# Differential attention: order of the work-bank uses inside a step, and of the ScalarE softmax and evacuations

A Trainium2 kernel in raw Bass, reviewed for correctness before it was run.

## The reference

~~~python
import math
import jax, jax.numpy as jnp
from jax import lax
import numpy as np
D_MODEL = 1024
BATCH = 1
SEQ = 128
DEPTH = 2
DEC_BATCH = 1
DEC_SEQ = 1024
PAST_LEN = 128
GRID_W = 64
N_MIXERS = 2
N_DIFF_LAYERS = (DEPTH + 1) // 2
N_GQA_LAYERS = DEPTH // 2
DIFF_HEADS = 8
DIFF_HEAD_DIM = 64
DIFF_WIDTH = DIFF_HEADS * 2 * DIFF_HEAD_DIM
GQA_HEADS = 16
GQA_KV_HEADS = 4
GQA_GROUP = GQA_HEADS // GQA_KV_HEADS
GQA_HEAD_DIM = 64
GQA_Q_WIDTH = GQA_HEADS * GQA_HEAD_DIM
GQA_KV_WIDTH = GQA_KV_HEADS * GQA_HEAD_DIM
ROPE_DIM = 64
ROPE_THETA = 10000.0
D_FF = 2816
CONV_WIDTH = 3
Q_BLOCK = 128
NORM_EPS = 1e-6
N_MOD = 6
kernel_name = "hybrid_diffattn_gqa_convffn_dit_step"
def rms_norm(x, w):
    xf = x.astype(jnp.float32)
    y = xf * lax.rsqrt(jnp.mean(xf * xf, axis=-1, keepdims=True) + NORM_EPS)
    return (y * w.astype(jnp.float32)).astype(x.dtype)
def axial_rope_tables(n_tokens, dtype):
    n_rows = n_tokens // GRID_W
    row, col = jnp.meshgrid(jnp.arange(n_rows, dtype=jnp.float32),
                            jnp.arange(GRID_W, dtype=jnp.float32), indexing="ij")
    row, col = row.reshape(-1), col.reshape(-1)
    axis_dim = ROPE_DIM // 2
    inv_freq = ROPE_THETA ** (-jnp.arange(0, axis_dim, 2, dtype=jnp.float32) / axis_dim)
    ang_r = row[:, None] * inv_freq
    ang_c = col[:, None] * inv_freq
    ang = jnp.concatenate([ang_r, ang_r, ang_c, ang_c], axis=-1)
    return jnp.cos(ang).astype(dtype), jnp.sin(ang).astype(dtype)
def rotate_half_axial(x):
    a = ROPE_DIM // 2
    h = a // 2
    xr, xc = x[..., :a], x[..., a:]
    rh = lambda u: jnp.concatenate([-u[..., h:], u[..., :h]], axis=-1)
    return jnp.concatenate([rh(xr), rh(xc)], axis=-1)
def apply_rope(x, cos, sin):
    return x * cos + rotate_half_axial(x) * sin
def sweep_query_blocks(block_fn, q):
    *lead, s, d = q.shape
    nb = s // Q_BLOCK
    qb = jnp.moveaxis(q.reshape(*lead, nb, Q_BLOCK, d), -3, 0)
    out = lax.map(block_fn, qb)
    out = jnp.moveaxis(out, 0, -3)
    return out.reshape(*out.shape[:-3], s, out.shape[-1])
def diff_qkv(h, w_qkv, rope):
    b, s, _ = h.shape
    q, k, v = jnp.split(h @ w_qkv, 3, axis=-1)
    heads = lambda t: t.reshape(b, s, DIFF_HEADS, 2 * DIFF_HEAD_DIM).transpose(0, 2, 1, 3)
    q, k, v = heads(q), heads(k), heads(v)
    if rope is not None:
        cos, sin = rope
        def rot(t):
            t5 = t.reshape(b, DIFF_HEADS, s, 2, DIFF_HEAD_DIM)
            return apply_rope(t5, cos[:, None], sin[:, None]).reshape(t.shape)
        q, k = rot(q), rot(k)
    return q, k, v
def diff_attend(q, k, v, lam_params, lam_init, subln_w):
    lp = lam_params.astype(jnp.float32)
    lam = jnp.exp(jnp.sum(lp[0] * lp[1])) - jnp.exp(jnp.sum(lp[2] * lp[3])) + lam_init
    k1, k2 = k[..., :DIFF_HEAD_DIM], k[..., DIFF_HEAD_DIM:]
    scale = DIFF_HEAD_DIM ** -0.5
    def block(qb):
        q1, q2 = qb[..., :DIFF_HEAD_DIM], qb[..., DIFF_HEAD_DIM:]
        p1 = jax.nn.softmax(jnp.einsum("bhqd,bhkd->bhqk", q1, k1).astype(jnp.float32) * scale, axis=-1)
        p2 = jax.nn.softmax(jnp.einsum("bhqd,bhkd->bhqk", q2, k2).astype(jnp.float32) * scale, axis=-1)
        a = (p1 - lam * p2).astype(v.dtype)
        return jnp.einsum("bhqk,bhkd->bhqd", a, v)
    o = sweep_query_blocks(block, q)
    o = rms_norm(o, subln_w) * (1.0 - lam_init)
    b, nh, s, dv = o.shape
    return o.transpose(0, 2, 1, 3).reshape(b, s, nh * dv)
def gqa_qkv(h, w_qkv, q_norm_w, k_norm_w, rope):
    b, s, _ = h.shape
    qkv = h @ w_qkv
    q = qkv[..., :GQA_Q_WIDTH].reshape(b, s, GQA_KV_HEADS, GQA_GROUP, GQA_HEAD_DIM).transpose(0, 2, 3, 1, 4)
    k = qkv[..., GQA_Q_WIDTH:GQA_Q_WIDTH + GQA_KV_WIDTH].reshape(b, s, GQA_KV_HEADS, GQA_HEAD_DIM).transpose(0, 2, 1, 3)
    v = qkv[..., GQA_Q_WIDTH + GQA_KV_WIDTH:].reshape(b, s, GQA_KV_HEADS, GQA_HEAD_DIM).transpose(0, 2, 1, 3)
    q, k = rms_norm(q, q_norm_w), rms_norm(k, k_norm_w)
    if rope is not None:
        cos, sin = rope
        q, k = apply_rope(q, cos, sin), apply_rope(k, cos, sin)
    return q, k, v
def gqa_attend(q, k, v):
    scale = GQA_HEAD_DIM ** -0.5
    def block(qb):
        p = jax.nn.softmax(jnp.einsum("bhgqd,bhkd->bhgqk", qb, k).astype(jnp.float32) * scale, axis=-1)
        return jnp.einsum("bhgqk,bhkd->bhgqd", p.astype(v.dtype), v)
    o = sweep_query_blocks(block, q)
    b, hk, g, s, d = o.shape
    return o.transpose(0, 3, 1, 2, 4).reshape(b, s, hk * g * d)
def conv_ffn(h, w_up, conv_w, conv_b, w_down):
    u = h @ w_up
    s = u.shape[1]
    up = jnp.pad(u, ((0, 0), (1, 1), (0, 0)))
    u = up[:, :s] * conv_w[0] + up[:, 1:s + 1] * conv_w[1] + up[:, 2:s + 2] * conv_w[2] + conv_b
    g, val = jnp.split(u, 2, axis=-1)
    return (jax.nn.silu(g) * val) @ w_down
def adaln_params(cond, mod_w, mod_b):
    m = jax.nn.silu(cond) @ mod_w + mod_b
    return jnp.split(m[:, None, :], N_MOD, axis=-1)
def modulate(x, norm_w, shift, scale):
    return rms_norm(x, norm_w) * (1.0 + scale) + shift
def lambda_init(layer_idx):
    return 0.8 - 0.6 * math.exp(-0.3 * layer_idx)
def setup_inputs(seed: int = 0) -> dict:
    key = jax.random.key(seed)
    ks = jax.random.split(key, 25)
    nrm = lambda k, shape: jax.random.normal(k, shape, jnp.float32)
    dh2 = 2 * DIFF_HEAD_DIM
    return {
        "x_prompt": nrm(ks[0], (BATCH, SEQ, D_MODEL)),
        "x_sample": nrm(ks[1], (DEC_BATCH, DEC_SEQ, D_MODEL)),
        "cache_k_diff": nrm(ks[2], (DEC_BATCH, N_DIFF_LAYERS, DIFF_HEADS, PAST_LEN, dh2)),
        "cache_v_diff": nrm(ks[3], (DEC_BATCH, N_DIFF_LAYERS, DIFF_HEADS, PAST_LEN, dh2)),
        "cache_k_gqa": nrm(ks[4], (DEC_BATCH, N_GQA_LAYERS, GQA_KV_HEADS, PAST_LEN, GQA_HEAD_DIM)),
        "cache_v_gqa": nrm(ks[5], (DEC_BATCH, N_GQA_LAYERS, GQA_KV_HEADS, PAST_LEN, GQA_HEAD_DIM)),
        "c": nrm(ks[6], (DEC_BATCH, D_MODEL)),
        "c_ctx": nrm(ks[7], (D_MODEL,)),
        "mod_w": nrm(ks[8], (DEPTH, D_MODEL, N_MOD * D_MODEL)) * D_MODEL ** -0.5,
        "mod_b": nrm(ks[9], (DEPTH, N_MOD * D_MODEL)) * 0.02,
        "norm_attn": 1.0 + 0.05 * nrm(ks[10], (DEPTH, D_MODEL)),
        "norm_ffn": 1.0 + 0.05 * nrm(ks[11], (DEPTH, D_MODEL)),
        "w_qkv_diff": nrm(ks[12], (N_DIFF_LAYERS, D_MODEL, 3 * DIFF_WIDTH)) * D_MODEL ** -0.5,
        "w_o_diff": nrm(ks[13], (N_DIFF_LAYERS, DIFF_WIDTH, D_MODEL)) * DIFF_WIDTH ** -0.5,
        "lambda_diff": 0.1 * nrm(ks[14], (N_DIFF_LAYERS, 4, DIFF_HEAD_DIM)),
        "subln_diff": 1.0 + 0.05 * nrm(ks[15], (N_DIFF_LAYERS, dh2)),
        "w_qkv_gqa": nrm(ks[16], (N_GQA_LAYERS, D_MODEL, GQA_Q_WIDTH + 2 * GQA_KV_WIDTH)) * D_MODEL ** -0.5,
        "w_o_gqa": nrm(ks[17], (N_GQA_LAYERS, GQA_Q_WIDTH, D_MODEL)) * GQA_Q_WIDTH ** -0.5,
        "q_norm_gqa": 1.0 + 0.05 * nrm(ks[18], (N_GQA_LAYERS, GQA_HEAD_DIM)),
        "k_norm_gqa": 1.0 + 0.05 * nrm(ks[19], (N_GQA_LAYERS, GQA_HEAD_DIM)),
        "w_up": nrm(ks[20], (DEPTH, D_MODEL, 2 * D_FF)) * D_MODEL ** -0.5,
        "conv_w": nrm(ks[21], (DEPTH, CONV_WIDTH, 2 * D_FF)) * CONV_WIDTH ** -0.5,
        "conv_b": nrm(ks[22], (DEPTH, 2 * D_FF)) * 0.02,
        "w_down": nrm(ks[23], (DEPTH, D_FF, D_MODEL)) * D_FF ** -0.5,
        "final_norm": 1.0 + 0.05 * nrm(ks[24], (D_MODEL,)),
    }
def reference(x_prompt, x_sample, cache_k_diff, cache_v_diff, cache_k_gqa, cache_v_gqa, c, c_ctx,
              mod_w, mod_b, norm_attn, norm_ffn, w_qkv_diff, w_o_diff, lambda_diff, subln_diff,
              w_qkv_gqa, w_o_gqa, q_norm_gqa, k_norm_gqa, w_up, conv_w, conv_b, w_down, final_norm):
    def token_mixer(h, l, rope, ctx_kv):
        j = l // N_MIXERS
        if l % N_MIXERS == 0:
            q, k, v = diff_qkv(h, w_qkv_diff[j], rope)
            kk, vv = (k, v) if ctx_kv is None else (jnp.concatenate([ctx_kv[0], k], axis=2),
                                                     jnp.concatenate([ctx_kv[1], v], axis=2))
            o = diff_attend(q, kk, vv, lambda_diff[j], lambda_init(l), subln_diff[j])
            return o @ w_o_diff[j], k, v
        q, k, v = gqa_qkv(h, w_qkv_gqa[j], q_norm_gqa[j], k_norm_gqa[j], rope)
        kk, vv = (k, v) if ctx_kv is None else (jnp.concatenate([ctx_kv[0], k], axis=2),
                                                 jnp.concatenate([ctx_kv[1], v], axis=2))
        o = gqa_attend(q, kk, vv)
        return o @ w_o_gqa[j], k, v
    def layer(x, cond, l, rope, ctx_kv):
        sh_a, sc_a, g_a, sh_f, sc_f, g_f = adaln_params(cond, mod_w[l], mod_b[l])
        o, k, v = token_mixer(modulate(x, norm_attn[l], sh_a, sc_a), l, rope, ctx_kv)
        x = x + g_a * o
        f = conv_ffn(modulate(x, norm_ffn[l], sh_f, sc_f), w_up[l], conv_w[l], conv_b[l], w_down[l])
        return x + g_f * f, k, v
    xp = x_prompt
    kd, vd, kg, vg = [], [], [], []
    for l in range(DEPTH):
        xp, k, v = layer(xp, c_ctx[None, :], l, None, None)
        if l % N_MIXERS == 0:
            kd.append(k); vd.append(v)
        else:
            kg.append(k); vg.append(v)
    y_prompt = rms_norm(xp, final_norm)
    new_k_diff = jnp.stack(kd, axis=1)
    new_v_diff = jnp.stack(vd, axis=1)
    new_k_gqa = jnp.stack(kg, axis=1)
    new_v_gqa = jnp.stack(vg, axis=1)
    xs = x_sample
    rope = axial_rope_tables(xs.shape[1], xs.dtype)
    for l in range(DEPTH):
        j = l // N_MIXERS
        if l % N_MIXERS == 0:
            ctx_kv = (cache_k_diff[:, j], cache_v_diff[:, j])
        else:
            ctx_kv = (cache_k_gqa[:, j], cache_v_gqa[:, j])
        xs, _, _ = layer(xs, c, l, rope, ctx_kv)
    y_sample = rms_norm(xs, final_norm)
    return (y_prompt, y_sample, new_k_diff, new_v_diff, new_k_gqa, new_v_gqa)
_drawn_inputs = setup_inputs
def setup_inputs(seed=0):
    import zlib
    import numpy as np
    out = dict(_drawn_inputs(seed))
    spreads = {}
    factors = {'cache_k_gqa': 5.487, 'cache_v_gqa': 5.064, 'q_norm_gqa': 8.0, 'conv_b': 3.801}
    for name, (base, spread) in spreads.items():
        noise = np.random.default_rng([zlib.crc32(name.encode()), seed]).standard_normal(out[name].shape)
        drawn = base * np.exp(spread * noise) if base else spread * noise
        out[name] = __import__('jax').numpy.asarray(drawn.astype(out[name].dtype))
    for name, factor in factors.items():
        out[name] = (out[name] * factor).astype(out[name].dtype)
    return out
~~~

## The kernel before

This version passed the check below.

Parts that the change does not touch are left out, as marked.

~~~python
from collections import namedtuple
from contextlib import ExitStack
import numpy as np
import concourse.bass as bass
from concourse import mybir
F32 = mybir.dt.float32
F32R = mybir.dt.float32r
ALU = mybir.AluOpType
ACT = mybir.ActivationFunctionType
AX = mybir.AxisListType
P = 128
D = 1024
KC = D // P
NS = 1024
NP = 128
T = NS + NP
TT = T // P
NB = 384
NN = T // NB
PAST = 128
EPS = 1e-6
GRID_W = 64
HEADS = 8
DH = 64
SCALE = DH ** -0.5
KW = PAST + NS + NP
QT = NS // P
NKEY = PAST + NS
D_FF = 2816
FC = D_FF // P
GROUPS = FC // 2
PADT = NS + 1 + NP
WORK = 6
LAMBDA_INIT = 0.2
SH_A, SC_A, G_A, SH_F, SC_F, G_F = (KC * i for i in range(6))
NMOD = 6 * KC
# ... lines 37 to 45 left out
class Ring:
    def __init__(self, before, per_head, names, head):
        self.names = {n: i for i, n in enumerate(names)}
        assert len(self.names) == len(names)
        self.before, self.per_head, self.head = before, per_head, head
        self.index = 0 if head is None else head
# ... lines 52 to 83 left out
def build(nc, a):
# ... lines 85 to 87 left out
    with ctx:
        sb = lambda n, s, d=F32: ctx.enter_context(nc.sbuf_tensor(n, s, d))
        g.PS = ctx.enter_context(nc.psum_tensor("psum", [P, 8, 512], F32))
# ... lines 91 to 101 left out
        g.x_save = nc.dram_tensor("x_save", [P, KC, T], F32, kind="Internal").ap()
# ... lines 103 to 106 left out
        g.oh_save = nc.dram_tensor("oh_save", [HEADS, P, T], F32, kind="Internal").ap()
        g.ol_save = nc.dram_tensor("ol_save", [HEADS, P, T], F32, kind="Internal").ap()
        g.k_save = nc.dram_tensor("k_save", [2, P, 2, KW], F32, kind="Internal").ap()
        g.v_save = nc.dram_tensor("v_save", [2, P, (KW // P) * P], F32, kind="Internal").ap()
        with ExitStack() as s:
            g.x = s.enter_context(nc.sbuf_tensor("x_a", [P, KC, T], F32))
            phase_input(g)
            phase_norm(g, 0)
        for layer in range(2):
            with ExitStack() as s:
                (phase_diff_attention, phase_gqa_attention)[layer](g)
            with ExitStack() as s:
                g.x = s.enter_context(nc.sbuf_tensor(f"x_{layer}", [P, KC, T], F32))
# ... lines 120 to 122 left out
PC_C, PC_CTX, PC_NA, PC_NF, PC_FIN, PC_SUB, PC_QN, PC_KN = 0, 8, 16, 32, 48, 56, 57, 58
PC_MB = P
PC_CW = 2 * P
PC_CB = PC_CW + 2 * 3 * 2 * FC
def scope(g, name, sbufs, sems, shared=None, reused=False):
    s = ExitStack()
    held = {n: s.enter_context(g.nc.sbuf_tensor(f"{name}_{n}", shape, dt)) for n, (shape, dt) in sbufs.items()}
    for n in sems.split():
        if reused:
            held[n] = g.nc.alloc_semaphore(name=f"{name}_{n}")
        elif shared is None:
            held[n] = s.enter_context(g.nc.semaphore(f"{name}_{n}"))
        else:
            if n not in shared:
                shared[n] = g.stack.enter_context(g.nc.semaphore(n))
# ... lines 138 to 142 left out
def phase_input(g):
# ... lines 144 to 152 left out
    with stack, nc.Block() as block:
        @block.sync
        def _(sp):
            sp.wait_ge(b.zeroed, 1)
            R = b.rows
# ... lines 158 to 376 left out
OUT_DMAS = (1, 4)
# ... lines 378 to 395 left out
OUT_LOADS = 16 * 2 * (HEADS - 1)
# ... lines 397 to 400 left out
def store_output(g, pool, b, h, p, last, y, start):
    t0, n = PAIRS[p]
    pieces = 2 * (len(PAIRS) * h + p)
    cols = slice(t0 * P, (t0 + n) * P)
    y = y[:, 0:n * P]
# ... lines 406 to 423 left out
WO_ORDER = [(m, n) for m in range(KC - 2) for n in range(NN)] + [(m, n) for n in range(NN) for m in (KC - 2, KC - 1)]
DN_ORDER = [(m, n) for n in range(NN) for m in range(KC)]
WO_END = {m: max(i for i, (mm, _) in enumerate(WO_ORDER) if mm == m) + 1 for m in range(KC)}
# ... lines 427 to 510 left out
def phase_trunk(g, layer):
# ... lines 512 to 521 left out
    DN = KC * NN
# ... lines 523 to 905 left out
SWAP = 16 * 8
STACK = 16 * 4
# ... lines 908 to 915 left out
                eng.dma_start(dst[half * DH:(half + 1) * DH, m, :].bitcast(F32), src[m * DH:(m + 1) * DH, :].bitcast(F32)).then_inc(sem, 16)
def rotate_step(step, link, dve, x, lo_part, hi_part, off, width, cos, sin, rot=None):
    s = slice(off, off + NS)
    rot = lo_part[:, s].bitcast(F32) if rot is None else rot
    if step == 0:
        link(dve.tensor_tensor(x[:, s], x[:, s], cos[:, :], ALU.mult))
    elif step == 1:
        link(dve.tensor_tensor(rot, rot, sin[:, :], ALU.mult))
    elif step == 2:
        link(dve.tensor_tensor(x[:, s], x[:, s], rot, ALU.add))
    elif step == 3:
        link(dve.tensor_copy(hi_part[:, 0:width], x[:, 0:width]))
    else:
        link(dve.tensor_tensor(lo_part[:, 0:width], x[:, 0:width], hi_part[:, 0:width].bitcast(F32), ALU.subtract))
def rotate_and_split(link, dve, x, lo_part, hi_part, off, width, cos, sin, rot=None):
    for step in range(ROPE_STEPS):
        rotate_step(step, link, dve, x, lo_part, hi_part, off, width, cos, sin, rot)
ROPE_STEPS = 5
def scores(g, pe, b, m, t):
    spans = [(n, n * NB, NB) for n in range(NN)] if t < QT else [(0, NKEY, P)]
    for n, key, width in spans:
        for q in (b.qsh, b.qsl):
            last = pe.matmul(g.PS[:, 3 * m + n, 0:width], q[:, m, t * P:(t + 1) * P], b.ks[:, m, key:key + width],
                             start=q is b.qsh, stop=q is b.qsl)
    return last
def banks(g, m, t):
    return g.PS[:, 3 * m:3 * m + 3, 0:NB] if t < QT else g.PS[:, 3 * m, 0:P]
def like_banks(row, t):
    return row.rearrange("p (n t) -> p n t", n=NN) if t < QT else row[:, 0:P]
def keys(t):
    return NKEY if t < QT else P
TILES = QT + 1
STEPS = TILES + 1
def groups_of(t):
    return [(0, 3), (3, 3), (6, 3)] if t < QT else [(0, 1)]
PAIRS = [(0, 2), (2, 2), (4, 2), (6, 2), (8, 1)]
def transposes(g, pe, bank, row, c0, n):
    for c in range(n):
        last = pe.transpose(g.PS[:, bank, c * P:(c + 1) * P], row[:, (c0 + c) * P:(c0 + c + 1) * P], g.ident[:, :])
    return last
def value_chunk(t0, c):
    return c if t0 < QT else KW // P - 1
def phase_diff_attention(g):
    nc, a, PS = g.nc, g.a, g.PS
    w = chunks(a.w_qkv_diff[0])
    b, stack = scope(g, "da", {
        "cos": ([P, NS], F32), "sin": ([P, NS], F32),
        "q": ([P, T], F32), "k": ([P, KW], F32), "vt": ([P, T], F32),
        "nqh": ([P, 2, T], F32R), "nql": ([P, 2, T], F32R), "nkh": ([P, 2, KW], F32R), "nkl": ([P, 2, KW], F32R),
        "rk": ([P, NS], F32), "rq": ([P, NS], F32),
        "v": ([P, KW // P, P], F32), "e0": ([P, 2, NKEY], F32), "e1": ([P, NKEY], F32),
        "pt": ([P, TT, 2 * P], F32), "o": ([P, 2, 2 * P], F32), "sq": ([P, 2, 2 * P], F32), "y": ([P, 2, 2 * P], F32),
        "yh": ([P, 2 * P], F32R), "yl": ([P, 2 * P], F32R), "ck": ([P, P], F32), "ko": ([P, P], F32),
        "nb": ([P, 2], F32), "l": ([P, 2], F32), "rl": ([P, 1], F32), "c2": ([P, 1], F32), "el": ([P, TT], F32),
        "ms": ([P, 5, 2], F32), "r": ([P, 5, 2], F32), "wsub": ([P, 1], F32)},
        "tab w_in0 w_in1 w_hi w_lo free0 free1 full s_mm nmax exp prob rope kswap qswap"
        " ck_in cv_in ko_out v_out r_d y_out sub soft y_split wo_in0 wo_in1 wo_hi wo_lo o_in", reused=True)
    free = {WORK: b.free0, WORK + 1: b.free1}
    w_in = [b.w_in0, b.w_in1]
    PROJ = [("k", 0), ("k", 1), ("k", 2), ("q", 0), ("q", 1), ("q", 2), ("v", 0), ("v", 1), ("v", 2)]
    PV_AT, ST_AT, BC_AT = {2: [0], 4: [1], 6: [2], 8: [3], 9: [4]}, {3: [0], 5: [1], 7: [2], 9: [3, 4]}, {4: [0], 6: [1], 8: [2], 9: [3, 4]}
    K_ROPE, Q_ROPE = {4: (0, 1), 5: (2, 3), 6: (4,)}, {7: (0, 1, 2), 8: (3, 4)}
    W_HI_AT = {1: "q", 4: "v", 7: "k"}
    Y0 = 3
    def step_uses(s, ahead):
        u = [("vt", i) for i in range(3)] if s == 0 else [("T", s - 1, i) for i in range(len(groups_of(s - 1)))]
        if ahead and s < len(PROJ):
            u += [("W",) + PROJ[s]]
        u += [("PV", p) for p in PV_AT.get(s, [])]
        u += [("ST", p) for p in ST_AT.get(s, [])]
        if ahead and s in (2, 3):
            u += [("ck",) if s == 2 else ("ko",)]
        u += [("BC", p) for p in BC_AT.get(s, [])]
        return u
    FIRST = [("W", "k", 0), ("W", "k", 1), ("W", "k", 2), ("ck",), ("ko",), ("W", "q", 0), ("W", "q", 1), ("W", "q", 2),
             ("W", "v", 0), ("W", "v", 1), ("W", "v", 2)]
    BODY = [u for s in range(STEPS) for u in step_uses(s, True)]
    LAST = [u for s in range(STEPS) for u in step_uses(s, False)]
    assert len(BODY) % 2 == 0
    AFTER_PV = len(BODY) - BODY.index(("PV", 4)) - 1
    DONE_BEFORE_LAST = len(FIRST) + (HEADS - 1) * len(BODY)
    UNIT = {"k": 0, "q": 1, "v": 2}
    COL = {"q": 0, "k": HEADS, "v": 2 * HEADS}
    Head = namedtuple("Head", "index pair odd")
    def heads(eng, first, body):
        first(Ring(0, 0, FIRST, None))
        with eng.Fori(0, HEADS // 2 - 1) as i:
            for odd in range(2):
                body(Head(2 * i + odd, i, odd), Ring(len(FIRST) + odd * len(BODY), 2 * len(BODY), BODY, i), True, True)
        pair = HEADS // 2 - 1
        body(Head(HEADS - 2, pair, 0), Ring(len(FIRST) + (HEADS - 2) * len(BODY), 0, BODY, 0), True, False)
        body(Head(HEADS - 1, pair, 1), Ring(len(FIRST) + (HEADS - 1) * len(BODY), 0, LAST, 0), False, False)
    def after(h, n):
        return Head(h.index + n, h.pair + (h.odd + n) // 2, (h.odd + n) % 2)
    HEAD0 = Head(0, 0, 0)
    def slot(h, x):
        return (3 * h.odd + UNIT[x]) % 2
    def loaded(h, x):
        return 16 * (3 * h.pair + (3 * h.odd + UNIT[x]) // 2 + 1)
    def unit(h, x):
        return 3 * h.index + UNIT[x]
    with stack, nc.Block() as block:
        @block.sync
        def _(sp):
            def load_w(h, x, fresh=False):
                if not fresh:
                    sp.wait_ge(b.w_lo, unit(h, x) - 1)
                sp.dma_start(g.wr[:, slot(h, x), :, :], w[:, :, bass.ds((COL[x] + h.index) * P, P)]).then_inc(w_in[slot(h, x)], 16)
            def one(ap, h):
                return ap[0, 0, bass.ds(h.index, 1)].rearrange("o s d -> (o s) d")
            def cached_keys(h):
                sp.dma_start(b.ck[:, :], one(a.cache_k_diff, h)).then_inc(b.ck_in, 16)
            def new_keys(h, ring):
                ring.wait_read(sp, free, ("ko",))
                sp.dma_start(one(a.new_k_diff, h), b.ko[:, :]).then_inc(b.ko_out, 16)
            def swap_keys(h, ring):
                used = [] if h is HEAD0 else [(b.rope, 2 * ROPE_STEPS * h.index)]
                wait_both(sp, ring.read(free, ("W", "k", 1)), ring.read(free, ("W", "k", 2)), *used)
                rope_swap(sp, b.rk[:, :], b.k[:, PAST:NKEY], b.kswap)
            def swap_queries(h, ring):
                used = [] if h is HEAD0 else [(b.rope, 2 * ROPE_STEPS * h.index)]
                wait_both(sp, ring.read(free, ("W", "q", 1)), ring.read(free, ("W", "q", 2)), *used)
                rope_swap(sp, b.rq[:, :], b.q[:, 0:NS], b.qswap)
            def first(ring):
                load_w(HEAD0, "k", fresh=True)
                load_w(HEAD0, "q", fresh=True)
                cached_keys(HEAD0)
                sp.dma_start(b.cos[:, :], a.rope_cos).then_inc(b.tab, 16)
                load_w(HEAD0, "v")
                swap_keys(HEAD0, ring)
                load_w(after(HEAD0, 1), "k")
                new_keys(HEAD0, ring)
                swap_queries(HEAD0, ring)
                load_w(after(HEAD0, 1), "q")
                load_w(after(HEAD0, 1), "v")
            def body(h, ring, ahead, ahead2):
                if not ahead:
                    sp.wait_ge(b.w_lo, 3 * HEADS)
                    sp.wait_ge(b.full, DONE_BEFORE_LAST)
                    first_out_weights(g, sp, b, 0)
                wait_both(sp, (b.full, ring.before + ring.index * ring.per_head - AFTER_PV), (b.v_out, 16 * h.index + 16))
                sp.dma_start(b.v[:, 0, :], one(a.cache_v_diff, h)).then_inc(b.cv_in, 16)
                ring.wait_read(sp, free, ("vt", 2))
                sp.dma_start(one(a.new_v_diff, h), b.v[:, KW // P - 1, :]).then_inc(b.v_out, 16)
                if not ahead:
                    sp.wait_ge(b.y_out, 32 * len(PAIRS) * (HEADS - 1) + 16)
                    load_outputs(g, sp, b)
                    return
                cached_keys(after(h, 1))
                if ahead2:
                    load_w(after(h, 2), "k")
                swap_keys(after(h, 1), ring)
                new_keys(after(h, 1), ring)
                if ahead2:
                    load_w(after(h, 2), "q")
                swap_queries(after(h, 1), ring)
                if ahead2:
                    load_w(after(h, 2), "v")
            heads(sp, first, body)
            sp.wait_ge(b.o_in, OUT_LOADS)
            sp.wait_ge(b.ko_out, 16 * HEADS)
            sp.wait_ge(b.v_out, 16 * HEADS + 16)
        @block.scalar
        def _(act):
            def w_hi(h, x):
                act.wait_ge(w_in[slot(h, x)], loaded(h, x))
                act.activation(g.wh[:, slot(h, x), :, :], g.wr[:, slot(h, x), :, :], ACT.Copy).then_inc(b.w_hi, 1)
            def copy_out(ring, use, dst, cols, parts=1, scale=1.0):
                act.wait_ge(b.full, ring.done(use))
                src = PS[:, ring.bank(use), 0:cols]
                act.activation(dst, src.rearrange("p (n t) -> p n t", n=parts) if parts > 1 else src, ACT.Copy, scale=scale)\
                    .then_inc(free[ring.bank(use)], 1)
            def project(ring, x, n):
                dst, off = {"k": (b.k, PAST), "q": (b.q, 0), "v": (b.vt, 0)}[x]
                copy_out(ring, ("W", x, n), dst[:, off + n * NB:off + (n + 1) * NB], NB, scale=SCALE if x == "q" else 1.0)
            def softmax(h, t):
                for m in range(2):
                    e = b.e0[:, t % 2, :] if m == 0 else b.e1[:, :]
                    act.wait_ge(b.nmax, 2 * (TILES * h.index + t) + m + 1)
                    act.activation(like_banks(e, t), banks(g, m, t), ACT.Exp, bias=b.nb[:, m:m + 1],
                                   accum_out=b.l[:, m:m + 1]).then_inc(b.exp, 1)
            def outputs(ring, h, p):
                n = PAIRS[p][1] * P
                if p >= 2:
                    ring.wait_read(act, free, ("BC", p - 2))
                act.wait_ge(b.full, ring.done(("PV", p)))
                act.activation(b.sq[:, p % 2, 0:n], PS[:, ring.bank(("PV", p)), 0:n], ACT.Square)
                copy_out(ring, ("PV", p), b.o[:, p % 2, 0:n], n)
            def others(ring, h, use):
                if use[0] == "PV":
                    outputs(ring, h, use[1])
                if use[0] == "W":
                    project(ring, *use[1:])
                if use[0] == "ck":
                    copy_out(ring, use, b.k[:, 0:PAST], P)
                if use[0] == "ko":
                    if h is not None:
                        act.wait_ge(b.ko_out, 16 * h.index + 16)
                    copy_out(ring, use, b.ko[:, :], P)
            def first(ring):
                w_hi(HEAD0, "k")
                w_hi(HEAD0, "q")
                for use in FIRST:
                    others(ring, None, use)
                    if use == ("W", "k", 2):
                        w_hi(HEAD0, "v")
                    if use == ("W", "q", 2):
                        w_hi(after(HEAD0, 1), "k")
                softmax(HEAD0, 0)
            def body(h, ring, ahead, ahead2):
                for s in range(STEPS):
                    for use in step_uses(s, ahead):
                        if use[0] == "vt":
                            if use[1] == 0:
                                act.wait_ge(b.v_out, 16 * h.index + 16)
                            copy_out(ring, use, b.v[:, 1 + 3 * use[1]:4 + 3 * use[1], :], NB, 3)
                        if use[0] == "T":
                            t, (c0, n) = use[1], groups_of(use[1])[use[2]]
                            dst = b.pt[:, c0:c0 + n, (t % 2) * P:(t % 2 + 1) * P]
                            copy_out(ring, use, dst if n > 1 else dst[:, 0, :], n * P, n)
                    if 0 < s < TILES:
                        softmax(h, s)
                    for use in step_uses(s, ahead):
                        others(ring, h, use)
                    if ahead and s in (1, 4):
                        w_hi(after(h, 1), W_HI_AT[s])
                    if ahead2 and s == 7:
                        w_hi(after(h, 2), "k")
                    if not ahead and s in (2, 3):
                        if s == 2:
                            act.wait_ge(b.full, DONE_BEFORE_LAST)
                        first_out_weights_hi(g, act, b, 0, s - 2)
                if ahead:
                    softmax(after(h, 1), 0)
            heads(act, first, body)
        @block.gpsimd
        def _(pool):
            def w_lo(h, x):
                pool.wait_ge(b.w_hi, unit(h, x) + 1)
                pool.tensor_tensor(g.wl[:, slot(h, x), :, :], g.wr[:, slot(h, x), :, :], g.wh[:, slot(h, x), :, :].bitcast(F32),
                                   ALU.subtract).then_inc(b.w_lo, 1)
            def root(ring, p):
                n = PAIRS[p][1]
                ring.wait_read(pool, free, ("ST", p))
                pool.tensor_tensor(b.r[:, p, 0:n], b.ms[:, p, 0:n], g.half[:, 0:n], ALU.pow).then_inc(b.r_d, 1)
            def store(ring, h, p, last):
                ring.wait_read(pool, free, ("BC", p))
                store_output(g, pool, b, h.index, p, last, b.y[:, (h.odd + p) % 2, :], Y0)
            def first(ring):
                pool.memset(b.v[:, KW // P - 1, :], 0.0).then_inc(b.v_out, 16)
                for i in range(Y0):
                    pool.memset(b.y[:, 0, i:i + 1], 0.0).then_inc(b.y_split, 1)
                pool.dma_start(b.sin[:, :], a.rope_sin).then_inc(b.y_out, 16)
                for x in "kqv":
                    w_lo(HEAD0, x)
                w_lo(after(HEAD0, 1), "k")
            def body(h, ring, ahead, ahead2):
                for s in range(STEPS):
                    for p in ST_AT.get(s, []):
                        root(ring, p)
                    for p in BC_AT.get(s - 1, []):
                        store(ring, h, p, not ahead)
                    if ahead and s in (1, 4):
                        w_lo(after(h, 1), W_HI_AT[s])
                    if ahead2 and s == 7:
                        w_lo(after(h, 2), "k")
                    if not ahead and s in (2, 3):
                        first_out_weights_lo(g, pool, b, s - 2)
                for p in BC_AT[STEPS - 1]:
                    store(ring, h, p, not ahead)
            heads(pool, first, body)
            pool.wait_ge(b.y_split, 2 * len(PAIRS) * HEADS + Y0)
        @block.tensor
        def _(pe):
            def project(ring, h, x, n):
                if n == 0:
                    pe.wait_ge(b.w_lo, unit(h, x) + 1)
                ring.wait_free(pe, free, ("W", x, n))
                linear_bank(g, pe, ring.bank(("W", x, n)), g.wh[:, slot(h, x)], g.wl[:, slot(h, x)], n).then_inc(b.full, 1)
            def do(ring, h, use):
                what, bank = use[0], ring.bank(use)
                if what == "W":
                    return project(ring, after(h, 1) if ring.head is not None else h, *use[1:])
                ring.wait_free(pe, free, use)
                out = PS[:, bank, :]
                if what == "vt":
                    for c in range(3):
                        t = 3 * use[1] + c
                        last = pe.transpose(out[:, c * P:(c + 1) * P], b.vt[:, t * P:(t + 1) * P], g.ident[:, :])
                elif what == "ck":
                    pe.wait_ge(b.ck_in, 16 * (h.index + 1) + 16 if ring.head is not None else 16)
# ... lines 1207 to 1210 left out
                elif what == "T":
                    t, (c0, n) = use[1], groups_of(use[1])[use[2]]
                    if use[2] == 0:
                        pe.wait_ge(b.prob, TILES * h.index + t + 1)
                    last = transposes(g, pe, bank, b.e0[:, t % 2, :], c0, n)
                elif what == "PV":
                    t0, n = PAIRS[use[1]]
                    if use[1] == 0:
                        pe.wait_ge(b.cv_in, 16 * h.index + 16)
                    evacuated = [("T", t, i) for t in range(t0, t0 + n) for i in range(len(groups_of(t)))]
                    evacuated = [u for u in evacuated if ring.bank(u) != bank]
                    if evacuated:
# ... lines 1223 to 1232 left out
                elif what == "BC":
                    p = use[1]
                    pe.wait_ge(b.r_d, len(PAIRS) * h.index + p + 1)
                    for i in range(PAIRS[p][1]):
                        last = pe.matmul(out[:, i * P:(i + 1) * P], b.r[:, p, i:i + 1].to_broadcast([P, P]), g.ident[:, :],
                                         start=True, stop=True)
                last.then_inc(b.full, 1)
            def scores_by_rows(h, t):
# ... lines 1241 to 1243 left out
                if h is not HEAD0:
                    pe.wait_ge(b.exp, 2 * (TILES * h.index + t))
                for n, key, width in spans:
                    for x, (q, k) in enumerate(((b.nqh, b.nkh), (b.nql, b.nkh), (b.nqh, b.nkl))):
# ... lines 1248 to 1253 left out
            def first(ring):
                for use in FIRST:
                    do(ring, HEAD0, use)
                scores_by_rows(HEAD0, 0)
            def body(h, ring, ahead, ahead2):
                for s in range(STEPS):
                    if 0 < s < TILES:
                        scores_by_rows(h, s)
                    for use in step_uses(s, ahead):
                        if ahead and s == STEPS - 1 and use == ("BC", 3):
                            scores_by_rows(after(h, 1), 0)
                        do(ring, h, use)
            heads(pe, first, body)
        @block.vector
        def _(dve):
# ... lines 1269 to 1284 left out
            def maxima(h, t):
                for m in range(2):
                    dve.wait_ge(b.s_mm, 2 * (TILES * h.index + t) + m + 1)
                    dve.reduce_max(b.nb[:, m:m + 1], banks(g, m, t), AX.XY if t < QT else AX.X, negate=True).then_inc(b.nmax, 1)
            def combine(h, t):
                link = Chain(dve, b.soft, 3 * (TILES * h.index + t))
                e0, e1 = b.e0[:, t % 2, 0:keys(t)], b.e1[:, 0:keys(t)]
                dve.wait_ge(b.exp, 2 * (TILES * h.index + t) + 2)
                link(dve.reciprocal(b.rl[:, :], b.l[:, 1:2]))
                link(dve.scalar_tensor_tensor(b.c2[:, :], b.l[:, 0:1], b.rl[:, :], g.lam[:, 0:1], ALU.mult, ALU.mult))
# ... lines 1295 to 1301 left out
            def normalise(ring, h, p):
                n, use = PAIRS[p][1] * P, ("BC", p)
                dve.wait_ge(b.full, ring.done(use))
                dve.wait_ge(b.y_split, 2 * (len(PAIRS) * h.index + p) + Y0 - 2)
                dve.scalar_tensor_tensor(b.y[:, (h.odd + p) % 2, 0:n], b.o[:, p % 2, 0:n], b.wsub[:, :], PS[:, ring.bank(use), 0:n],
                                         ALU.mult, ALU.mult).then_inc(free[ring.bank(use)], 1)
            def first(ring):
# ... lines 1309 to 1312 left out
                maxima(HEAD0, 0)
            def body(h, ring, ahead, ahead2):
                for s in range(TILES):
                    for p in BC_AT.get(s - 1, []):
                        normalise(ring, h, p)
                    if s:
                        maxima(h, s)
                    if ahead and s in K_ROPE:
                        if s == min(K_ROPE):
                            ring.wait_read(dve, free, ("ck",))
                            ring.wait_read(dve, free, ("ko",))
                        rope(after(h, 1), "k", K_ROPE[s])
                    if ahead and s in Q_ROPE:
                        rope(after(h, 1), "q", Q_ROPE[s])
                    combine(h, s)
                    for p in ST_AT.get(s, []):
                        mean_square(ring, p)
                for p in BC_AT[TILES - 1]:
                    normalise(ring, h, p)
                for p in ST_AT[TILES]:
                    mean_square(ring, p)
                for p in BC_AT[TILES]:
                    normalise(ring, h, p)
                if ahead:
                    maxima(after(h, 1), 0)
            heads(dve, first, body)
def gqa_columns(ap, p):
    return ap[:, :, D + p * P:D + (p + 1) * P]
def phase_gqa_keys(g):
    nc, a, PS = g.nc, g.a, g.PS
    w = chunks(a.w_qkv_gqa[0])
    b, stack = scope(g, "gk", {
        "wr": ([P, 2, KC, P], F32), "wh": ([P, 2, KC, P], F32R), "wl": ([P, 2, KC, P], F32R),
        "cos": ([P, NS], F32), "sin": ([P, NS], F32), "k": ([P, KW], F32), "vt": ([P, T], F32), "sq": ([P, T], F32),
        "nkh": ([P, KW], F32R), "nkl": ([P, KW], F32R), "v": ([P, KW // P, P], F32),
        "ck": ([P, P], F32), "ko": ([P, P], F32), "ms": ([P, TT, 2], F32), "r": ([P, TT, 2], F32)},
        "tab w_in0 w_in1 w_hi w_lo mm out ck_in cv_in kt k_d sq_d stat ms_d r_d bc normed ko_t ko_d kswap rope vt_t v_d saved")
    w_in = [b.w_in0, b.w_in1]
    with stack, nc.Block() as block:
# ... lines 1352 to 1383 left out
        def _(act):
# ... lines 1385 to 1389 left out
            for p in range(2):
# ... lines 1391 to 1398 left out
                act.wait_ge(b.mm, 2 * p + 2)
                act.activation(b.vt[:, :].rearrange("p (n t) -> p n t", n=NN), PS[:, 3:6, 0:NB], ACT.Copy).then_inc(b.out, 1)
                if p == 0:
                    w_hi(2)
# ... lines 1403 to 1423 left out
        def _(pe):
            for p in range(2):
# ... lines 1426 to 1451 left out
                for i in range(3):
                    for c in range(3):
                        t = 3 * i + c
                        last = pe.transpose(PS[:, 3 + i, c * P:(c + 1) * P], b.vt[:, t * P:(t + 1) * P], g.ident[:, :])
                    last.then_inc(b.vt_t, 1)
        @block.vector
# ... lines 1458 to 1476 left out
def phase_gqa_attention(g):
# ... lines 1478 to 1489 left out
    PAIR_AT = {2: 0, 4: 1, 6: 2, 8: 3, 9: 4}
    BC0 = 2 * P
    ROPE_AT = 4
    sq = b.nql[:, :].bitcast(F32)
    def step_uses(s, ahead1, ahead2):
        u = []
        if s >= 1:
            u += [("T", s - 1, m, i) for m in range(2) for i in range(len(groups_of(s - 1)))]
        if ahead1 and s == 1:
            u += [("QS",)]
# ... lines 1500 to 1507 left out
    FIRST = [("W", 0), ("W", 1), ("W", 2), ("QS",), ("QB", 0), ("QB", 1), ("QB", 2), ("V", 0), ("V", 1), ("V", 2)]
    BODY, NEXT, LAST = listed(True, True), listed(True, False), listed(False, False)
    assert len(BODY) % 2 == 0
    def chunks_of_q(eng, first, body):
        first(Ring(0, 0, FIRST, None))
        with eng.Fori(0, HEADS - 2) as j:
            body(j, j // 4, Ring(len(FIRST), len(BODY), BODY, j), True, True)
        before = len(FIRST) + (HEADS - 2) * len(BODY)
        body(HEADS - 2, (HEADS - 2) // 4, Ring(before, 0, NEXT, 0), True, False)
        body(HEADS - 1, (HEADS - 1) // 4, Ring(before + len(NEXT), 0, LAST, 0), False, False)
    def next_pair(j):
        return (j + 1) // 4
    with stack, nc.Block() as block:
        @block.sync
        def _(sp):
# ... lines 1523 to 1547 left out
            def body(j, p, ring, ahead1, ahead2):
                if ahead2:
                    load_w(j + 2)
                if ahead1:
                    sp.wait_ge(b.qst, 2 * STACK * j + 2 * STACK)
                    swap(j + 1, ring)
                    sp.wait_ge(b.s_mm, 2 * TILES * j + 2 * TILES)
                    keys_in(j + 1, next_pair(j))
                    sp.wait_ge(b.rope, ROPE_STEPS * j + 2 * ROPE_STEPS)
# ... lines 1557 to 1559 left out
                else:
                    sp.wait_ge(b.w_lo, HEADS)
                    sp.wait_ge(b.full, len(FIRST) + (HEADS - 2) * len(BODY))
                    first_out_weights(g, sp, b, 1)
                    sp.wait_ge(b.y_out, 32 * len(PAIRS) * (HEADS - 1) + 16)
                    load_outputs(g, sp, b)
            chunks_of_q(sp, first, body)
            sp.wait_ge(b.o_in, OUT_LOADS)
        @block.scalar
        def _(act):
# ... lines 1570 to 1579 left out
            def squares(j):
                act.activation(sq, b.q[:, :], ACT.Square).then_inc(b.sq_d, 1)
            def softmax(j, t, m):
                act.wait_ge(b.nmax, 2 * (TILES * j + t) + m + 1)
                act.activation(like_banks(b.e[:, m, t % 2, :], t), banks(g, m, t), ACT.Exp, bias=b.nb[:, m:m + 1],
                               accum_out=b.l[:, t % 4, m:m + 1]).then_inc(b.exp, 1)
# ... lines 1586 to 1596 left out
            def body(j, p, ring, ahead1, ahead2):
                for s in range(STEPS):
# ... lines 1599 to 1607 left out
                    for m in range(2):
                        for use in uses:
                            if use[0] == "T" and use[2] == m and use[3] != 1:
                                t, (c0, n) = use[1], groups_of(use[1])[use[3]]
                                dst = b.pt[:, m, c0:c0 + n, (t % 2) * P:(t % 2 + 1) * P]
                                copy_out(ring, use, dst if n > 1 else dst[:, 0, :], n * P, n)
                        if s < TILES:
                            softmax(j, s, m)
                    for use in uses:
                        if use[0] == "PV":
                            n = PAIRS[use[1]][1] * P
                            act.wait_ge(b.y_split, 2 * (len(PAIRS) * j + use[1]) + 1)
                            act.wait_ge(b.full, ring.done(use))
                            act.activation(b.y[:, 0:n], PS[:, ring.bank(use), 0:n], ACT.Copy).then_inc(b.pv_out, 1)
# ... lines 1622 to 1625 left out
        def _(pool):
# ... lines 1627 to 1652 left out
            chunks_of_q(pool, first, body)
            pool.wait_ge(b.y_split, 2 * len(PAIRS) * HEADS + 1)
        @block.tensor
        def _(pe):
            def do(ring, j, use):
# ... lines 1658 to 1672 left out
                elif what == "T":
                    _, t, m, i = use
                    if i == 0:
                        pe.wait_ge(b.exp, 2 * (TILES * j + t) + m + 1)
                    c0, n = groups_of(t)[i]
                    last = transposes(g, pe, bank, b.e[:, m, t % 2, :], c0, n)
                elif what == "PV":
                    t0, n = PAIRS[use[1]]
                    t = t0 + n - 1
                    pe.wait_ge(b.rl_d, len(PAIRS) * j + use[1] + 1)
                    for i in range(n):
                        for m in range(2):
# ... lines 1685 to 1697 left out
            def body(j, p, ring, ahead1, ahead2):
                for s in range(STEPS):
# ... lines 1700 to 1703 left out
                    for m in range(2):
                        if s < TILES:
                            if s:
                                pe.wait_ge(b.exp, 2 * (TILES * j + s) + m - 1)
                            scores(g, pe, b, m, s).then_inc(b.s_mm, 1)
                        for use in uses:
# ... lines 1710 to 1716 left out
        def _(dve):
# ... lines 1718 to 1738 left out
            def body(j, p, ring, ahead1, ahead2):
                for s in range(STEPS):
                    uses = step_uses(s, ahead1, ahead2)
                    for m in range(2):
                        if s < TILES:
                            dve.wait_ge(b.s_mm, 2 * (TILES * j + s) + m + 1)
                            dve.reduce_max(b.nb[:, m:m + 1], banks(g, m, s), AX.XY if s < QT else AX.X, negate=True)\
                                .then_inc(b.nmax, 1)
                        if m == 0 and s in PAIR_AT:
                            t0, n = PAIRS[PAIR_AT[s]]
                            dve.wait_ge(b.exp, 2 * (TILES * j + t0 + n))
                            dve.reciprocal(b.rl[:, 0:n, :], b.l[:, t0 % 4:t0 % 4 + n, :]).then_inc(b.rl_d, 1)
                        for use in uses:
                            if use[0] == "T" and use[2] == m and use[3] == 1:
                                t, (c0, n) = use[1], groups_of(use[1])[use[3]]
                                dve.wait_ge(b.full, ring.done(use))
                                dst, src = b.pt[:, m, c0:c0 + n, (t % 2) * P:(t % 2 + 1) * P], PS[:, ring.bank(use), 0:n * P]
                                dve.tensor_copy(dst, src.rearrange("p (c q) -> p c q", c=n)).then_inc(free[ring.bank(use)], 1)
                    for use in uses:
                        if use[0] == "PV":
                            n = PAIRS[use[1]][1] * P
                            dve.wait_ge(b.pv_out, len(PAIRS) * j + use[1] + 1)
                            dve.tensor_tensor(b.y[:, 0:n], b.y[:, 0:n], PS[:, ring.bank(use), BC0:BC0 + n], ALU.mult)\
                                .then_inc(free[ring.bank(use)], 1)
# ... lines 1763 to 1772 left out
INPUTS = ["x_prompt", "x_sample", "cache_k_diff", "cache_v_diff", "cache_k_gqa", "cache_v_gqa", "c", "c_ctx", "mod_w",
          "mod_b", "norm_attn", "norm_ffn", "w_qkv_diff", "w_o_diff", "lambda_diff", "subln_diff", "w_qkv_gqa",
          "w_o_gqa", "q_norm_gqa", "k_norm_gqa", "w_up", "conv_w", "conv_b", "w_down", "final_norm"]
OUTPUTS = {"y_prompt": (1, NP, D), "y_sample": (1, NS, D), "new_k_diff": (1, 1, 8, NP, P), "new_v_diff": (1, 1, 8, NP, P),
           "new_k_gqa": (1, 1, 4, NP, DH), "new_v_gqa": (1, 1, 4, NP, DH)}
def kernel(**inputs):
# ... lines 1779 to 1783 left out
    tensors = {n: nc.dram_tensor(n, v.shape, F32, kind="ExternalInput").ap() for n, v in arrays.items()}
    for n, shape in OUTPUTS.items():
        tensors[n] = nc.dram_tensor(n, shape, F32, kind="ExternalOutput").ap()
# ... lines 1787 to 1790 left out
~~~

## The change

Within each step of the differential-attention head loop, the next head's projection piece moves to the front of the work-bank sequence. TensorE then has independent matmuls to run while the softmax chain of the current tile is still going. ScalarE correspondingly does the tile's exponentials at the start of the step, before evacuating the transposes of the previous tile. The set of uses, their number and the two work banks stay as they were.

~~~diff
--- before.py
+++ after.py
@@ -977,11 +977,10 @@
     K_ROPE, Q_ROPE = {4: (0, 1), 5: (2, 3), 6: (4,)}, {7: (0, 1, 2), 8: (3, 4)}
     W_HI_AT = {1: "q", 4: "v", 7: "k"}
     Y0 = 3
     def step_uses(s, ahead):
-        u = [("vt", i) for i in range(3)] if s == 0 else [("T", s - 1, i) for i in range(len(groups_of(s - 1)))]
-        if ahead and s < len(PROJ):
-            u += [("W",) + PROJ[s]]
+        u = [("W",) + PROJ[s]] if ahead and s < len(PROJ) else []
+        u += [("vt", i) for i in range(3)] if s == 0 else [("T", s - 1, i) for i in range(len(groups_of(s - 1)))]
         u += [("PV", p) for p in PV_AT.get(s, [])]
         u += [("ST", p) for p in ST_AT.get(s, [])]
         if ahead and s in (2, 3):
             u += [("ck",) if s == 2 else ("ko",)]
@@ -1123,8 +1122,10 @@
                         w_hi(after(HEAD0, 1), "k")
                 softmax(HEAD0, 0)
             def body(h, ring, ahead, ahead2):
                 for s in range(STEPS):
+                    if 0 < s < TILES:
+                        softmax(h, s)
                     for use in step_uses(s, ahead):
                         if use[0] == "vt":
                             if use[1] == 0:
                                 act.wait_ge(b.v_out, 16 * h.index + 16)
@@ -1132,10 +1133,8 @@
                         if use[0] == "T":
                             t, (c0, n) = use[1], groups_of(use[1])[use[2]]
                             dst = b.pt[:, c0:c0 + n, (t % 2) * P:(t % 2 + 1) * P]
                             copy_out(ring, use, dst if n > 1 else dst[:, 0, :], n * P, n)
-                    if 0 < s < TILES:
-                        softmax(h, s)
                     for use in step_uses(s, ahead):
                         others(ring, h, use)
                     if ahead and s in (1, 4):
                         w_hi(after(h, 1), W_HI_AT[s])
~~~

## The check

The check is the build for the chip, then a run in the instruction-level simulator with its race detector on. The run must end, and the outputs must be finite and agree with the reference within bounds. The ways it can end:

A. it passes
B. a data race: two accesses to the same memory (SBUF, PSUM or DRAM) that nothing orders, a PSUM bank conflict among them
C. a semaphore race: a wait that different increments can meet, or an increment or clear that is not ordered with a wait and can change what the wait sees
D. deadlock or hang: instructions wait on each other for ever, whether the build finds the cycle, the simulator stops, or the run times out
E. NaN or inf turns up in an output or on the way
F. wrong values: finite, but they differ from the reference by more than the check allows
G. a read of memory that was never written or still holds another tile's data, or an access out of bounds
H. the build refuses the kernel: no space, an operand or instruction that the hardware rules do not allow, or a check of the builder such as low-precision accumulation
I. the chip stops the program with an error

## The review, before the run

**How the work banks are shared.** Two PSUM banks, `WORK` and `WORK + 1`, alternate by position in `FIRST`/`BODY`. TensorE calls `ring.wait_free(pe, free, use)` before each use, so use k+2 needs use k evacuated. `copy_out` waits `b.full >= ring.done(use)` and then increments `free[ring.bank(use)]`. The body of `Ring` is not shown. This reading follows from its use, from the two banks and from `assert len(BODY) % 2 == 0`.

**The place that deserves the least trust: TensorE order against ScalarE order.**
- TensorE walks `step_uses` in list order. With the change, step 0 is W(k,0), vt0, vt1, vt2. Steps 1 to 8 begin W, T0, T1, T2.
- ScalarE walks the same list twice. The first pass handles only `"vt"` and `"T"`. The second pass, `others(ring, h, use)`, handles `"W"`.
- ScalarE therefore still evacuates vt0, vt1, vt2 and only then W. The list moved W to the front, but the two passes did not change places.

**With numbers, head 0, step 0.**
- `FIRST` has 11 uses, indices 0 to 10. ScalarE evacuates all of them, which leaves `free0` = 6 and `free1` = 5.
- W(k,0) is index 11 on bank 7. It needs `free1 >= 5`, so it runs and `full` becomes 12.
- vt0 is index 12 on bank 6. It needs `free0 >= 6`, so it runs and `full` becomes 13.
- vt1 is index 13 on bank 7. It needs `free1 >= 6`, which means W(k,0) must be evacuated first.
- ScalarE copies vt0 at `full >= 13`, then waits for vt1 at `full >= 14`.
- Only `project` frees W(k,0), and it stands after that wait in ScalarE's program.
- TensorE waits for ScalarE to free W, while ScalarE waits for TensorE to write vt1. No other engine increments `free1` for that use.

Before the change the list was vt0, vt1, vt2, W. The evacuation order matched the fill order, so this cycle did not exist. Steps 1 to 8 now have the same shape with T0, T1, T2. The last head has no W because `ahead` is false, but it is never reached.

**What the other engines do meanwhile.** VectorE finishes `combine` for tile 0 and stops at `s_mm` for tile 1, which TensorE never computes. SyncE stops in `ring.wait_read(sp, free, ("vt", 2))`. GpSimd stops at its next step's `w_hi`. None of them can break the cycle.

**Checked and found safe up to the stop.**
- The W operands are ready: `pe.wait_ge(b.w_lo, unit(h, x) + 1)` for head 1's k is met by `w_lo(after(HEAD0, 1), "k")` in `first`.
- The early W writes bank 7 only after index 9 was evacuated, so there is no bank conflict.
- `len(BODY)` is unchanged. `("PV", 4)` lies in step 9, which has no W, so `AFTER_PV` and `DONE_BEFORE_LAST` keep their values.
- Shapes, dtypes and operand forms are untouched, so the build has nothing new to refuse.

**Moved softmax.**
- `e0[:, s % 2]` was last read by T(s-2), whose copies ScalarE waited for in step s-1.
- `e1` and `l` are read by `combine(s-1)`. For `e1`, that was formerly covered by the T copies, through `b.prob`. Now the only order is `nmax` from `maxima(h, s)`, later in VectorE's queue.
- This rests on VectorE finishing in order, which is weaker than before. It first matters at step 1, after the stop.
- `scores_by_rows(h, s)` precedes the step's uses on TensorE, so the earlier softmax adds no cycle of its own.

**Numerics.** The arithmetic is unchanged.

Chances: A 2%, B 2%, C 1%, D 93%, E 0%, F 1%, G 1%, H 0%, I 0%.

Forecast: D

## The result

The version deadlocked.

~~~text
DeadlockException: Deadlock detected!
simulate(): machine quiescent with 14 timeline(s) still parked — deadlock:
  core 0 I-1220: parked on SemWait { wait: SyncWait { sync_type: semaphore, id: 118, ant_name: Some("da_full"), wait_mode: sem_ge_reg, wait_value: None, wait_reg: Some("Activation_tmp_1217") }, receive_overhead_ns: 8 }
  core 0 I-1222: parked on DeviceAcquire { device: Engine { engine: Activation, component: WAIT_STAGE }, role: OTHER, parts: DeviceParts { mask: 65535, mode: 0 } }
  core 0 I-18950: parked on DeviceAcquire { device: Engine { engine: Pool, component: WAIT_STAGE }, role: OTHER, parts: DeviceParts { mask: 65535, mode: 0 } }
  core 0 I-2155: parked on SemWait { wait: SyncWait { sync_type: semaphore, id: 114, ant_name: Some("da_w_hi"), wait_mode: sem_ge_reg, wait_value: None, wait_reg: Some("Pool_tmp_2152") }, receive_overhead_ns: 35 }
  core 0 I-2876: parked on DeviceAcquire { device: Engine { engine: PE, component: WAIT_STAGE }, role: OTHER, parts: DeviceParts { mask: 65535, mode: 0 } }
  core 0 I-2876: parked on SemWait { wait: SyncWait { sync_type: semaphore, id: 117, ant_name: Some("da_free1"), wait_mode: sem_ge_reg, wait_value: None, wait_reg: Some("PE_tmp_2869") }, receive_overhead_ns: 29 }
  core 0 I-2877: parked on DeviceAcquire { device: Engine { engine: PE, component: WAIT_STAGE }, role: OTHER, parts: DeviceParts { mask: 65535, mode: 0 } }
  core 0 I-2878: parked on DeviceAcquire { device: Engine { engine: PE, component: WAIT_STAGE }, role: OTHER, parts: DeviceParts { mask: 65535, mode: 0 } }
  core 0 I-2880: parked on DeviceAcquire { device: Engine { engine: PE, component: WAIT_STAGE }, role: OTHER, parts: DeviceParts { mask: 65535, mode: 0 } }
  core 0 I-5301: parked on SemWait { wait: SyncWait { sync_type: semaphore, id: 119, ant_name: Some("da_s_mm"), wait_mode: sem_ge_reg, wait_value: None, wait_reg: Some("DVE_tmp_5298") }, receive_overhead_ns: 7 }
  core 0 I-5303: parked on DeviceAcquire { device: Engine { engine: DVE, component: WAIT_STAGE }, role: OTHER, parts: DeviceParts { mask: 65535, mode: 0 } }
  core 0 I-954: parked on SemWait { wait: SyncWait { sync_type: semaphore, id: 116, ant_name: Some("da_free0"), wait_mode: sem_ge_reg, wait_value: None, wait_reg: Some("SP_tmp_951") }, receive_overhead_ns: 0 }
  Core 0: ACT waits for PE, PE waits for ACT.
  The program has branches, so an instruction said to be still to come may never run.
[cut]
~~~

## The repair

A later version passed the same check. Against the failing version:

~~~diff
--- before.py
+++ after.py
@@ -1120,28 +1120,31 @@
                         w_hi(HEAD0, "v")
                     if use == ("W", "q", 2):
                         w_hi(after(HEAD0, 1), "k")
                 softmax(HEAD0, 0)
             def body(h, ring, ahead, ahead2):
                 for s in range(STEPS):
                     if 0 < s < TILES:
                         softmax(h, s)
                     for use in step_uses(s, ahead):
+                        if use[0] == "W":
+                            project(ring, *use[1:])
                         if use[0] == "vt":
                             if use[1] == 0:
                                 act.wait_ge(b.v_out, 16 * h.index + 16)
                             copy_out(ring, use, b.v[:, 1 + 3 * use[1]:4 + 3 * use[1], :], NB, 3)
                         if use[0] == "T":
                             t, (c0, n) = use[1], groups_of(use[1])[use[2]]
                             dst = b.pt[:, c0:c0 + n, (t % 2) * P:(t % 2 + 1) * P]
                             copy_out(ring, use, dst if n > 1 else dst[:, 0, :], n * P, n)
                     for use in step_uses(s, ahead):
-                        others(ring, h, use)
+                        if use[0] != "W":
+                            others(ring, h, use)
                     if ahead and s in (1, 4):
                         w_hi(after(h, 1), W_HI_AT[s])
                     if ahead2 and s == 7:
                         w_hi(after(h, 2), "k")
                     if not ahead and s in (2, 3):
                         if s == 2:
                             act.wait_ge(b.full, DONE_BEFORE_LAST)
                         first_out_weights_hi(g, act, b, 0, s - 2)
                 if ahead:
~~~

## Which parts matter

Each of these was run through the same check:

- only the part of the repair at lines 1129 to 1129 (from `if use[0] == "vt":`) of the failing version: failed with a data race ("PsumBankConflict: PSUM bank conflict (core 0): PE WRITE(psum) and the earlier Activation READ(psum) both use PSUM bank 7, partitions 0-31, and nothing orders them: the earlier instruction is Activation instruction #55 and engine PE is only synchronized with Activation instructions through #53. Two engines may not access one 2048-byte PSUM bank within the same 32-partition quadrant at the same time, reads included and whether or not their bytes overlap (here partitions 0-127 on Activation and 0-127 on PE): the bank is one single-ported RAM per partition a")
- only the part of the repair at lines 1138 to 1138 (from `others(ring, h, use)`) of the failing version: deadlocked, as before

## Why

**The fault.** `step_uses` now puts `("W",) + PROJ[s]` first. TensorE follows that list, one use after another. ScalarE's `body` walks it twice: the first loop evacuates only `"vt"` and `"T"`, and the second reaches `"W"` through `others(ring, h, use)`. The fill order changed and the evacuation order did not, while two banks alternate by list position.

**Head 0, step 0, counted out.** The body of `Ring` is left out above. Its counting is read from its use.

- `FIRST` has 11 uses, so W(k,0) has index 11 (bank 7), vt0 index 12 (bank 6), vt1 index 13 (bank 7) and vt2 index 14 (bank 6).
- TensorE's order is W(k,0), vt0, vt1. Before vt1, `ring.wait_free(pe, free, use)` needs bank 7 released after W(k,0).
- ScalarE's order is the copies of vt0, vt1 and vt2, then the copy of W(k,0). It passes vt0 and stops at vt1 on `act.wait_ge(b.full, ring.done(use))`.
- The `full` increment that ScalarE needs comes from TensorE's vt1, which stands behind TensorE's wait on `free1`.
- The `free1` increment that TensorE needs comes from ScalarE's copy of W(k,0), which stands behind ScalarE's wait on `full`.

**The tool's message fits.** ScalarE is parked on `da_full` and TensorE on `da_free1`, and the summary reads "ACT waits for PE, PE waits for ACT." The rest follows from the cycle:

- VectorE on `da_s_mm` fits the scores of tile 1, which TensorE computes after step 0.
- GpSimd on `da_w_hi` fits the next `w_lo`, whose `w_hi` ScalarE never reaches.
- SyncE on `da_free0` fits `ring.wait_read(sp, free, ("vt", 2))`, since vt2 is on bank 6.

**The repair.** The first loop now calls `project(ring, *use[1:])` for `"W"`, and the second loop skips `"W"`. ScalarE then copies W(k,0), vt0, vt1, vt2 in the order in which TensorE fills them. This removes the cycle itself, and the later version passed.

The part runs show that both halves are needed.

- **Only the added `project`** failed with a PSUM bank conflict on bank 7. W is then copied twice. After the first copy and vt1's copy, `free1` stands at 7, which is all that the next use of bank 7 needs: W(k,1) at index 15, with seven earlier uses there. TensorE may write bank 7 while the repeated ScalarE copy of W reads it. The repeat comes two copies after vt1's, which agrees with "synchronized with Activation instructions through #53" and a conflict at #55, if each copy counts as one instruction. The numbering itself is not explained by the message.
- **Only the skip** deadlocked as before, because then nothing in ScalarE's `body` evacuates W at all.

**What is not at fault.** The repair keeps both the moved `softmax(h, s)` and the new order in `step_uses`, so neither is wrong by itself. The fault lies in the new list order combined with the unchanged two-pass evacuation. Restoring the old list order and leaving ScalarE's softmax early would also match the two orders; not run.

**Not settled.** The wait values sit in registers, so the message does not print the trip. Head 0, step 0 comes from the count as the first place where the cycle can close.

## On a chip

A chip would hang as well, since both waits are the kernel's own semaphore waits and the increment that each engine owes the other stands behind its own blocked wait. The Trainium skill's page "Debugging Trainium Hangs" names an unsatisfiable set of semaphore waits as a cause of hangs; no chip run is shown.

## The review in hindsight

The review named the cause and chose the right letter. The deciding step was to set the two orders side by side: "The list moved W to the front, but the two passes did not change places." It then numbered the uses from index 11, which put W(k,0) and vt1 on the same bank, and found the only increment of `free1` for W(k,0) behind ScalarE's own wait. The parked engines agree with its account of VectorE, SyncE and GpSimd.

It also kept the moved softmax apart from the cycle, as adding "no cycle of its own". The repaired version keeps that move and passes, race detector included, so its note that the ordering there is "weaker than before" cost nothing.

## What to carry to other kernels

When a shared list fixes the order in which one engine fills a small ring of buffers, check that each engine that empties them follows the same order: a wait for a later fill must not stand before the release that this fill needs. After reordering such a list, look for consumers that walk it in several filtered passes, and write out the first few uses with bank, fill order and release order. When an evacuation moves from one pass to another, add it in one and remove it from the other together: here doing it twice gave a bank conflict, and dropping it altogether gave the same deadlock.
